# A change to a kernel

A Trainium2 kernel in raw Bass. Each change is traced through the code before it is run; then its result is given, and at the end why.

## The inputs

From the reference program:

~~~python
D_MODEL = 1024
BATCH = 1
SEQ = 512
DEPTH = 2
N_A = DEPTH // 2
N_B = DEPTH - N_A
HG_DK = 128
HG_HEADS = D_MODEL // HG_DK
HG_DV = D_MODEL // HG_HEADS
HG_WIDTH = HG_HEADS * HG_DK
HG_VWIDTH = HG_HEADS * HG_DV
HG_CHUNK = 64
ATT_HD = 64
ATT_QH = D_MODEL // ATT_HD
ATT_KVH = 4
ATT_G = ATT_QH // ATT_KVH
WINDOW = 128
FFN_HIDDEN = -(-8 * D_MODEL // (3 * 256)) * 256
PLE_DIM = 256
DEEPNORM_ALPHA = (2.0 * DEPTH) ** 0.25
DEEPNORM_BETA = (8.0 * DEPTH) ** -0.25
LN_EPS = 1e-5
RMS_EPS = 1e-6
kernel_name = 'yoco_hgrn2_swa_sink_alibi_deepnorm'
_drawn_inputs = setup_inputs
def setup_inputs(seed: int = 0) -> dict:
    key = jax.random.key(seed)
    ks = jax.random.split(key, 24)
    D = D_MODEL
    nrm = lambda k, shape, scale: jax.random.normal(k, shape, jnp.float32) * scale
    kvd = ATT_KVH * ATT_HD
    qd = ATT_QH * ATT_HD
    return {
        'x': nrm(ks[0], (BATCH, SEQ, D), 1.0),
        'p': nrm(ks[1], (DEPTH, BATCH, SEQ, PLE_DIM), 1.0),
        'a_w_in': jnp.concatenate([
            nrm(ks[2], (N_A, D, 2 * HG_WIDTH), D ** -0.5),
            nrm(ks[3], (N_A, D, HG_VWIDTH), D ** -0.5 * DEEPNORM_BETA),
            nrm(ks[4], (N_A, D, HG_VWIDTH), D ** -0.5)], axis=-1),
        'a_lower_bound': nrm(ks[5], (N_A + 1, HG_WIDTH), 0.5),
        'a_norm_gain': 1.0 + nrm(ks[6], (N_A, HG_DV), 0.05),
        'a_w_out': nrm(ks[7], (N_A, HG_VWIDTH, D), HG_VWIDTH ** -0.5 * DEEPNORM_BETA),
        'kv_w': jnp.concatenate([
            nrm(ks[8], (D, kvd), D ** -0.5),
            nrm(ks[9], (D, kvd), D ** -0.5 * DEEPNORM_BETA)], axis=-1),
        'kv_b': nrm(ks[10], (2 * kvd,), 0.02),
        'b_w_q': nrm(ks[11], (N_B, D, qd), D ** -0.5),
        'b_b_q': nrm(ks[12], (N_B, qd), 0.02),
        'b_sinks': nrm(ks[13], (N_B, ATT_QH), 1.0),
        'b_w_out': nrm(ks[14], (N_B, qd, D), qd ** -0.5 * DEEPNORM_BETA),
        'b_b_out': nrm(ks[15], (N_B, D), 0.02),
        'ffn_w_gate_up': nrm(ks[16], (DEPTH, D, 2 * FFN_HIDDEN), D ** -0.5),
        'ffn_w_down': nrm(ks[17], (DEPTH, FFN_HIDDEN, D), FFN_HIDDEN ** -0.5 * DEEPNORM_BETA),
        'ple_w_up': nrm(ks[18], (DEPTH, PLE_DIM, D), PLE_DIM ** -0.5 * DEEPNORM_BETA),
        'ple_w_gate': nrm(ks[19], (DEPTH, D, D), D ** -0.5),
        'ple_b_gate': nrm(ks[20], (DEPTH, D), 0.02),
        'ln_gain': 1.0 + nrm(ks[21], (DEPTH, 3, D), 0.05),
        'ln_bias': nrm(ks[22], (DEPTH, 3, D), 0.02),
    }
def setup_inputs(seed=0):
    import zlib
    import numpy as np
    out = dict(_drawn_inputs(seed))
    spreads = {}
    factors = {'a_lower_bound': 4.652,
     'a_norm_gain': 5.055,
     'kv_b': 8.0,
     'b_b_q': 64.0,
     'b_sinks': 7.24,
     'b_b_out': 4.05,
     'ple_b_gate': 27.74}
    for name, (base, spread) in spreads.items():
        noise = np.random.default_rng([zlib.crc32(name.encode()), seed]).standard_normal(out[name].shape)
        drawn = base * np.exp(spread * noise) if base else spread * noise
        out[name] = __import__('jax').numpy.asarray(drawn.astype(out[name].dtype))
    for name, factor in factors.items():
        out[name] = (out[name] * factor).astype(out[name].dtype)
    return out
~~~

## The kernel

This version passes the check below. Parts that the changes do not touch are left out, as marked.

~~~python
from contextlib import ExitStack
import concourse.bass as bass
from concourse import mybir
F32 = mybir.dt.float32
F32R = mybir.dt.float32r
BF16 = mybir.dt.bfloat16
U16 = mybir.dt.uint16
ALU = mybir.AluOpType
ACT = mybir.ActivationFunctionType
AX_X = mybir.AxisListType.X
P = 128
def yoco_trunk(nc, x_in, p_in, a_w_in, a_lb, a_gain, a_w_out, kv_w, kv_b, w_q, b_q, sinks, w_o, b_o,
               w_gu, w_dn, w_up, w_gate, b_gate, ln_g, ln_b, out):
    S, D = x_in.shape[1:]
    NT = D // P
    TT = S // P
    HEADS = NT
    KVD = kv_w.shape[1] // 2
    KVH, HD = 4, 64
# ... lines 20 to 28 left out
    LEVELS = P.bit_length() - 1
    FT = F // P
    PARTS = [8, 8, FT - 16]
# ... lines 32 to 37 left out
    R_HG = 0
    R_WO = R_HG + HEADS
    at = R_WO + NT // 4
# ... lines 41 to 56 left out
    M_HG, M_GU, M_AT = 0, [[8, 16, 24], [38, 46, 54]], 30
    with ExitStack() as ctx:
# ... lines 59 to 66 left out
        mid_hi = sb("mid_hi", [P, NT, S], F32R)
        mid_lo = sb("mid_lo", [P, NT, S], F32R)
# ... lines 69 to 77 left out
        vec = sb("vec", [P, 160])
        lbs = sb("lbs", [P, 3, HEADS])
# ... lines 80 to 87 left out
        q_t, f_t, k_raw, k_dec, q_dec, g_t = (carve(S) for _ in range(6))
# ... lines 89 to 93 left out
        tot = [f_t] + [carve(S >> l) for l in range(1, LEVELS + 1)]
        o_sq, o_row, o_rms, o_inv, o_n, o_g = (carve(S) for _ in range(6))
        eye_m = carve(S // 2).bitcast(BF16)
        lvl_m = [carve(S // 4).bitcast(BF16) for _ in range(LEVELS)]
# ... lines 98 to 120 left out
        C_LB = C_PG + LAYERS * NT
        C_NG = C_LB + 2 * NT
        N_ALL = C_NG + 1
# ... lines 124 to 135 left out
        mid_ready = sem("mid_ready")
        sq_r, sf_r, sn_r, sg_r, vt_r = (sem(n) for n in ("sig_q", "sig_f", "sig_n", "sig_g", "v_copied"))
        q_r, f_r, k_r, g_r = (sem(n) for n in ("q_ready", "forget_ready", "k_ready", "gate_ready"))
        kd0_r, kd_r, qd_r, tot_r = (sem(n) for n in ("kdec_begun", "kdec_ready", "qdec_ready", "totals"))
        pe_vtr, vrow_r, pe_diag, pe_lvl, a_r = (sem(n) for n in
# ... lines 141 to 143 left out
        osq_r, orow_r, pe_ms, rms_r, oinv_r, on_r, og_r, oh_r = (
# ... lines 145 to 162 left out
        def freed(r):
            return r - (HEADS - 1)
        def x_before(n):
            return NT + 2 * NT * n
        def half(hf):
            return slice(hf * HALF, (hf + 1) * HALF)
        def f32(ap):
            return ap.bitcast(F32)
# ... lines 171 to 178 left out
        def _(sp):
# ... lines 180 to 190 left out
            sp.dma_start(vec_rows[C_LB - N_A:C_NG - N_A, 1, :], a_lb.rearrange("l (t p) -> (l t) p", p=P)
                         ).then_inc(vecs_landed, 16)
            sp.dma_start(vec_rows[C_NG - N_A:N_ALL - N_A, 1, :], a_gain).then_inc(vecs_landed, 16)
            sp.dma_start(x_rows, x_in.rearrange("b (t p) d -> p (b t) d", p=P)).then_inc(rows_landed, 16)
            def load(r, par, u, src, kt):
                s = 2 * par + u
                if not (isinstance(r, int) and r == 0):
# ... lines 198 to 200 left out
            def tile_of(w, n, k0, kt):
                return w[k0 * P:(k0 + kt) * P, bass.ds(n, P)].rearrange("(k p) n -> p k n", p=P)
# ... lines 203 to 212 left out
            with sp.Fori(1, HEADS) as h:
                head_units(h)
            square(R_WO, a_w_out[0])
            for layer in range(LAYERS):
# ... lines 217 to 225 left out
                for part, n in enumerate(PARTS):
                    with sp.Fori(0, n // 2) as i:
# ... lines 228 to 248 left out
        def _(pool):
# ... lines 250 to 256 left out
            for l in range(LEVELS):
                pool.memset(lvl_m[l], 1.0).then_inc(masks, 1)
            pool.wait_ge(masks, 1 + LEVELS)
            pool.affine_select(out=eye_m, in_=eye_m, compare_op=ALU.not_equal, fill=1.0, base=0,
                               pattern=[[0, TT], [-1, P]], channel_multiplier=1).then_inc(masks, 1)
            for l in range(LEVELS):
# ... lines 263 to 265 left out
            pool.wait_ge(masks, 2 + 2 * LEVELS)
            for l in range(LEVELS):
# ... lines 268 to 270 left out
            def head(h):
                pool.wait_ge(k_r, h + 1)
                if not isinstance(h, int):
                    pool.wait_ge(pe_kt, h)
                    pool.wait_ge(st_r, 3 * h)
                for l in range(LEVELS):
                    if l == 0:
                        pool.wait_ge(f_r, h + 1)
                    else:
                        pool.wait_ge(tot_r, LEVELS * h + l)
                    pair = tot[l].rearrange("p (b two) -> p b two", two=2)
                    pool.tensor_tensor(tot[l + 1], pair[:, :, 0], pair[:, :, 1], ALU.mult).then_inc(tot_r, 1)
                    if l == 0:
                        pool.tensor_copy(k_dec, k_raw).then_inc(kd0_r, 1)
            head(0)
            with pool.Fori(1, HEADS) as h:
                head(h)
            def centre(n):
                for hf in range(2):
                    pool.wait_ge(mean_r, 2 * n + hf + 1)
                    for k in range(NT):
                        pool.tensor_tensor(x[:, k, half(hf)], x[:, k, half(hf)], mean[:, half(hf)], ALU.subtract
# ... lines 293 to 312 left out
        def _(act):
            def split_hi(r, par, kt):
                for u in range(2):
                    s = 2 * par + u
                    act.wait_ge(w_landed[s], 16 * (r + 1))
                    if kt > NT:
                        layer = R_PLE.index(r if r in R_PLE else r - 1)
                        act.wait_ge(up_landed[s], 16 * (2 * layer + r - R_PLE[layer] + 1))
                    if not (isinstance(r, int) and r == 0):
                        act.wait_ge(unit_done, 4 * r + 2 * par - 2)
                    act.activation(w_hi[:, s, 0:kt * P], w_raw[:, s, 0:kt * P], ACT.Copy).then_inc(w_hi_ready, 1)
            split_hi(0, 0, NT)
            act.wait_ge(lb_ready, 1)
            act.activation(lbs[:, 0, :], lbs[:, 2, :], ACT.Sigmoid).then_inc(lb_ready, 1)
            for k in range(NT):
                act.wait_ge(x_f32, k + 1)
                act.activation(x_hi[:, k, :], x[:, k, :], ACT.Copy).then_inc(x_hi_ready, 1)
            def embedding_hi(layer):
                for k in range(PT):
                    act.wait_ge(turned, 1 + NT + PT * layer + k + 1)
                    act.activation(pe_hi[:, k, :], bank[:, 4 + k, :], ACT.Copy).then_inc(p_hi_ready, 1)
            embedding_hi(0)
            def project(i):
                act.wait_ge(unit_done, 4 * i + 2)
                act.activation(s_q, bank[:, 0, :], ACT.Sigmoid).then_inc(sq_r, 1)
                act.activation(s_f, bank[:, 1, :], ACT.Sigmoid).then_inc(sf_r, 1)
                act.activation(s_n, bank[:, 1, :], ACT.Sigmoid, scale=-1.0).then_inc(sn_r, 1)
            def project_vg(i):
                act.wait_ge(unit_done, 4 * i + 4)
                act.activation(v_t, bank[:, 2, :], ACT.Copy).then_inc(vt_r, 1)
                act.activation(s_g, bank[:, 3, :], ACT.Sigmoid).then_inc(sg_r, 1)
            def keys(h):
                act.wait_ge(pe_kt, h + 1)
                act.activation(kd_row[:, :, :], bank[:, 6, 0:3 * P].rearrange("p (c k) -> p c k", c=3), ACT.Copy
                               ).then_inc(kt_r, 1)
            def readout(h):
                act.wait_ge(pe_o, h + 1)
                act.activation(o_sq, bank[:, 6, :], ACT.Square).then_inc(osq_r, 1)
                act.activation(o_row, bank[:, 6, :], ACT.Copy).then_inc(orow_r, 1)
                act.wait_ge(pe_ms, h + 1)
                act.activation(o_rms, bank[:, 7, :], ACT.Sqrt, bias=eps_rms).then_inc(rms_r, 1)
            def mixed(h):
                act.wait_ge(og_r, h + 1)
                act.activation(mid_hi[:, bass.ds(h, 1), :].rearrange("p a s -> p (a s)"), o_g, ACT.Copy
                               ).then_inc(oh_r, 1)
            eps_rms = vec[:, N_ALL:N_ALL + 1]
            split_hi(0, 1, NT)
# ... lines 360 to 367 stand in the diff
                project(i)
                keys(i - 1)
                readout(i - 1)
# ... lines 371 to 378 stand in the diff
            def squares(n, r, par):
                pp = 2 * r + par
                if pp == NT // 2 - 1:
                    act.activation(vec[0:1, N_ALL + 1 + n:N_ALL + 2 + n], eps_rms[0:1, :], ACT.Sqrt)
                for u in range(2 if pp < NT // 2 - 1 else 1):
                    j = 2 * pp + u
                    act.wait_ge(y_r, (NT + 1) * n + j + 1)
                    if pp == 1:
                        act.wait_ge(sumsq_r, 6 * n + 1)
                    elif pp > 1:
                        act.wait_ge(sumsq_r, 6 * n + 2 * pp - 2 + u)
                    act.activation(sq[u], x[:, j, :], ACT.Square).then_inc(sq_done, 1)
            def norm(n, take_half=None):
                def last_square(hf):
                    if take_half is not None:
                        take_half(hf)
                    act.wait_ge(y_r, (NT + 1) * n + NT + hf)
                    if hf == 0:
                        act.wait_ge(sumsq_r, 6 * n + 5)
                    act.activation(sq[1][:, half(hf)], x[:, NT - 1, half(hf)], ACT.Square).then_inc(sq_done, 1)
                def deviation(hf):
                    act.wait_ge(mean_r, 2 * n + hf + 1)
                    act.activation(mean_sq[:, half(hf)], mean[:, half(hf)], ACT.Square).then_inc(msq_r, 1)
                    act.wait_ge(var_r, 4 * n + 2 * hf + 2)
                    act.activation(rstd[:, half(hf)], var[:, half(hf)], ACT.Sqrt).then_inc(std_r, 1)
                def apply(hf, ks):
                    for k in ks:
                        c = NT * n + k
                        done = x_before(n) + NT * hf + k + 1
                        act.wait_ge(nrm_r, 2 * NT * n + NT * hf + k + 1)
                        act.activation(x[:, k, half(hf)], x[:, k, half(hf)], ACT.Identity,
                                       scale=vec[:, C_G + c:C_G + c + 1], bias=vec[:, C_B + c:C_B + c + 1]
                                       ).then_inc(x_f32, 1)
                        if n < 3 * LAYERS - 1:
                            act.wait_ge(x_f32, done)
                            act.activation(x_hi[:, k, half(hf)], x[:, k, half(hf)], ACT.Copy
                                           ).then_inc(x_hi_ready, 1)
                last_square(0)
                deviation(0)
                last_square(1)
                apply(0, range(3))
# ... lines 420 to 430 left out
            def hidden(layer, part, i, par):
# ... lines 432 to 436 left out
                act.activation(mid_hi[:, bass.ds(2 * i + par, 1), :].rearrange("p a s -> p (a s)"), hid[par],
# ... lines 438 to 444 left out
            def gate(layer, i, par):
# ... lines 446 to 448 left out
                for u in range(2):
# ... lines 450 to 454 left out
                    act.activation(act_t[u], bank[:, 2 * par + u, :], ACT.Sigmoid, bias=vec[:, c:c + 1]
                                   ).then_inc(gate_r, 1)
            rounds(R_WO, 2, NT, NT, lambda i, par: squares(0, i, par), begun=True)
            norm(0)
            for layer in range(LAYERS):
                if layer == 1:
# ... lines 461 to 463 left out
                    for u in range(2):
                        for side in range(2):
                            at_ = slice(HD * side, HD * side + HD)
                            ins = act.activation(k_pad[at_, 2 * u + side, WIN:], bank[at_, u, :], ACT.Identity,
                                                 bias=vec[at_, C_KV + u:C_KV + u + 1])
# ... lines 469 to 471 left out
                    for u in range(2):
                        act.activation(v_cols[:, u, :], bank[:, 2 + u, :], ACT.Identity,
                                       bias=vec[:, C_KV + 2 + u:C_KV + 3 + u]
                                       ).then_inc(bank_free[1] if u else v_w, 1)
                    for n in range(QH + 3):
# ... lines 477 to 494 left out
                        if n >= 3 and (n - 3) % 2 == 1:
                            t = (n - 3) // 2
                            act.wait_ge(pv_done, 2 * t + 2)
                            act.activation(mid_hi[:, t, :], bank[:, 6, :], ACT.Copy).then_inc(ohi_r, 1)
                    def project_out(i, par):
                        r = R_AO + i
                        for u in range(2):
# ... lines 502 to 507 left out
                            act.activation(act_t[u], bank[:, 2 * par + u, :], ACT.Identity,
                                           bias=vec[:, C_BO + j:C_BO + j + 1]).then_inc(biased, 1)
                        squares(3, i, par)
                    def project_last(hf):
                        if hf == 0:
                            act.wait_ge(y_r, (NT + 1) * 3 + NT - 2)
                        last_tile(act_t[1], hf, R_AO + 1, 3, ACT.Identity, vec[:, C_BO + NT - 1:C_BO + NT]
# ... lines 515 to 518 left out
                for part, n in enumerate(PARTS):
# ... lines 520 to 525 left out
                    with act.Fori(0, n // 2 - 1) as i:
                        gate_up(i, NT)
                    gate_up(n // 2 - 1, n)
                    last = part == len(PARTS) - 1
                    rounds(R_DN[layer][part], 2, n, KMAX if last else NT,
                           lambda i, par: squares(3 * layer + 1, i, par) if last else None)
# ... lines 532 to 535 left out
                def gate_last(hf):
                    c = C_PG + NT * layer + NT - 1
                    last_tile(act_t[1], hf, R_PLE[layer] + 1, 3 * layer + 2, ACT.Sigmoid, vec[:, c:c + 1]
# ... lines 539 to 542 left out
        def _(dve):
            def split_lo(r, par, kt):
                for u in range(2):
                    s = 2 * par + u
                    dve.wait_ge(w_hi_ready, 4 * r + s + 1)
                    dve.tensor_tensor(w_lo[:, s, 0:kt * P], w_raw[:, s, 0:kt * P], f32(w_hi[:, s, 0:kt * P]),
                                      ALU.subtract).then_inc(w_lo_ready, 1)
            dve.memset(vec[:, N_ALL:N_ALL + 1], 1e-6)
            dve.wait_ge(turned, 1)
            dve.tensor_copy(vec[:, 0:N_A], bank[:, 4, 0:N_A])
            dve.tensor_copy(vec[:, N_A:N_ALL], bank[:, 4, P:P + N_ALL - N_A]).then_inc(turn_read, 1)
            dve.wait_ge(turn_read, 1)
            dve.tensor_tensor(lbs[:, 2, :], vec[:, C_LB:C_LB + NT], vec[:, C_LB + NT:C_LB + 2 * NT], ALU.subtract
                              ).then_inc(lb_ready, 1)
            for k in range(NT):
                dve.wait_ge(turned, 2 + k)
                dve.tensor_copy(x[:, k, :], bank[:, 4 + (k + 1) % 4, :]).then_inc(x_f32, 1)
                dve.wait_ge(x_hi_ready, k + 1)
                dve.tensor_tensor(x_lo[:, k, :], x[:, k, :], f32(x_hi[:, k, :]), ALU.subtract).then_inc(x_ready, 1)
            split_lo(0, 0, NT)
            dve.wait_ge(lb_ready, 2)
            dve.tensor_scalar(lbs[:, 1, :], lbs[:, 0, :], -1.0, 1.0, ALU.mult, ALU.add).then_inc(lb_ready, 1)
            def embedding_lo(layer):
                for k in range(PT):
                    dve.wait_ge(p_hi_ready, PT * layer + k + 1)
                    dve.tensor_tensor(pe_lo[:, k, :], bank[:, 4 + k, :], f32(pe_hi[:, k, :]), ALU.subtract
                                      ).then_inc(p_lo_ready, 1)
            embedding_lo(0)
            dve.memset(a_mat, 0.0).then_inc(a_r, 1)
            dve.wait_ge(lb_ready, 3)
            def project(i):
                dve.wait_ge(sq_r, i + 1)
                dve.scalar_tensor_tensor(q_t, bank[:, 0, :], QSCALE, s_q, ALU.mult, ALU.mult).then_inc(q_r, 1)
                dve.wait_ge(sf_r, i + 1)
                dve.tensor_scalar(f_t, s_f, lbs[:, 1, bass.ds(i, 1)], lbs[:, 0, bass.ds(i, 1)], ALU.mult, ALU.add
                                  ).then_inc(f_r, 1)
                dve.wait_ge(sn_r, i + 1)
                dve.tensor_scalar(k_raw, s_n, lbs[:, 1, bass.ds(i, 1)], None, ALU.mult).then_inc(k_r, 1)
            def gate_of(i):
                dve.wait_ge(sg_r, i + 1)
                dve.tensor_tensor(g_t, bank[:, 3, :], s_g, ALU.mult).then_inc(g_r, 1)
            def query(i):
# ... lines 585 to 591 stand in the diff
                dve.wait_ge(kd0_r, h + 1)
                for l in range(LEVELS):
                    dve.wait_ge(pe_lvl, LEVELS * h + l + 1)
                    dve.wait_ge(a_r, (LEVELS + 1) * h + l + 2)
                    if l:
                        dve.wait_ge(tot_r, LEVELS * h + l)
                        dve.wait_ge(kd_r, LEVELS * h + l)
                    dve.wait_ge(qd_r, (LEVELS + 1) * h + l + 1)
                    dve.tensor_tensor(second(q_dec, l), second(q_dec, l), totals(l, 0), ALU.mult).then_inc(qd_r, 1)
                    dve.tensor_tensor(first(k_dec, l), first(k_dec, l), totals(l, 1), ALU.mult).then_inc(kd_r, 1)
# ... lines 602 to 607 stand in the diff
                term = bank[:, 7, 0:3 * P].rearrange("p (c v) -> p c v", c=3)
                dve.tensor_copy(state[:, 0, :], term[:, 0, :]).then_inc(st_r, 1)
                for c in (1, 2):
# ... lines 611 to 654 stand in the diff
                us = range(2 if pp < NT // 2 - 1 else 1)
                dve.wait_ge(y_r, (NT + 1) * n + j + len(us))
                if pp == 0:
                    dve.tensor_tensor(sum_y, x[:, 0, :], x[:, 1, :], ALU.add).then_inc(sumy_r, 1)
                    dve.wait_ge(sq_done, (NT + 1) * n + 2)
                    dve.tensor_tensor(sum_sq, sq[0], sq[1], ALU.add).then_inc(sumsq_r, 1)
                else:
                    for u in us:
                        dve.wait_ge(sumy_r, 6 * n + 2 * pp - 1 + u)
                        dve.tensor_tensor(sum_y, sum_y, x[:, j + u, :], ALU.add).then_inc(sumy_r, 1)
                    for u in us:
                        dve.wait_ge(sq_done, (NT + 1) * n + j + u + 1)
                        dve.wait_ge(sumsq_r, 6 * n + 2 * pp - 1 + u)
                        dve.tensor_tensor(sum_sq, sum_sq, sq[u], ALU.add).then_inc(sumsq_r, 1)
            def free_bank(par):
                dve.engine_nop().then_inc(bank_free[par], 1)
            def norm(n, take_half):
                def moments(hf):
                    at_ = half(hf)
                    dve.wait_ge(stat_mm, 2 * n + hf + 1)
                    dve.tensor_copy(mean[:, at_], bank[:, 6 + hf, 0:HALF]).then_inc(mean_r, 1)
                    dve.wait_ge(msq_r, 2 * n + hf + 1)
                    dve.tensor_tensor(var[:, at_], bank[:, 6 + hf, HALF:S], mean_sq[:, at_], ALU.subtract
                                      ).then_inc(var_r, 1)
                    dve.wait_ge(var_r, 4 * n + 2 * hf + 1)
                    dve.tensor_scalar(var[:, at_], var[:, at_], 0.0, 1e-5, ALU.max, ALU.add).then_inc(var_r, 1)
                def invert(hf):
                    dve.wait_ge(std_r, 2 * n + hf + 1)
                    dve.reciprocal(rstd[:, half(hf)], rstd[:, half(hf)]).then_inc(rstd_r, 1)
                    dve.wait_ge(rstd_r, 2 * n + hf + 1)
                def low(hf, k):
                    if n < 3 * LAYERS - 1:
                        dve.wait_ge(x_hi_ready, x_before(n) + NT * hf + k + 1)
                        dve.tensor_tensor(x_lo[:, k, half(hf)], x[:, k, half(hf)], f32(x_hi[:, k, half(hf)]),
                                          ALU.subtract).then_inc(x_ready, 1)
                def scale(hf, k):
                    dve.wait_ge(cen_r, 2 * NT * n + NT * hf + k + 1)
                    dve.tensor_tensor(x[:, k, half(hf)], x[:, k, half(hf)], rstd[:, half(hf)], ALU.mult
                                      ).then_inc(nrm_r, 1)
                take_half(0)
                moments(0)
# ... lines 696 to 712 left out
            def rounds(r0, n, kt, next_kt, take, begun=False):
                for i in range(n):
                    if i or not begun:
                        split_lo(r0 + i, 1, kt)
                    take(i, 0)
                    if next_kt is not None or i < n - 1:
                        split_lo(r0 + i + 1, 0, kt if i < n - 1 else next_kt)
                    take(i, 1)
            def add_to_stream(n, r0, scale, final):
                def take(i, par):
                    r = r0 + i
                    for u in range(2):
# ... lines 725 to 728 left out
                        ins = dve.scalar_tensor_tensor(x[:, j, :], x[:, j, :], scale, bank[:, 2 * par + u, :],
                                                       ALU.mult, ALU.add)
# ... lines 731 to 739 left out
            def add_half(n, r, scale):
                def take(hf):
# ... lines 742 to 745 left out
                    at_ = x[:, NT - 1, half(hf)]
                    dve.scalar_tensor_tensor(at_, at_, scale, bank[:, 3 if hf == 0 else 0, 0:HALF],
                                             ALU.mult, ALU.add).then_inc(y_r, 1)
                return take
            def hidden(layer, part, i, par):
# ... lines 751 to 753 left out
                dve.tensor_tensor(hid[par], bank[:, 2 * par + 1, :], act_t[par], ALU.mult
                                  ).then_inc(bank_free[par], 1)
                dve.wait_ge(hhi_r[layer], n + 1)
                at_ = bass.ds(2 * i + par, 1)
                dve.tensor_tensor(mid_lo[:, at_, :].rearrange("p a s -> p (a s)"), hid[par],
                                  f32(mid_hi[:, at_, :]).rearrange("p a s -> p (a s)"), ALU.subtract
                                  ).then_inc(mid_ready, 1)
            rounds(R_WO, 2, NT, NT, add_to_stream(0, R_WO, ALPHA, True), begun=True)
            norm(0, add_half(0, R_WO + 1, ALPHA))
            for layer in range(LAYERS):
                if layer == 1:
                    split_lo(R_KV, 1, NT)
# ... lines 766 to 771 left out
                    split_lo(R_Q, 0, NT)
# ... lines 773 to 778 left out
                    def query_tile(j):
                        dve.wait_ge(unit_done, 4 * R_Q + j + 1)
                        dve.tensor_scalar(q_s[j % 2], bank[:, 7, :], vec[:, C_BQ + j:C_BQ + j + 1], ASCALE,
                                          ALU.add, ALU.mult).then_inc(q_ok, 1)
# ... lines 783 to 785 left out
                    for n in range(QH + 3):
                        b = n % 2
                        if n in SPLIT_AT:
                            split_lo(R_Q + SPLIT_AT[n] // 2, SPLIT_AT[n] % 2, NT)
                        if n < QH:
# ... lines 791 to 794 left out
                            dve.scalar_tensor_tensor(scores[b].rearrange("p b s -> p (b s)"), dist, -slope,
                                                     bank[:, 2 * b:2 * b + 2, :].rearrange("p a s -> p (a s)"),
                                                     ALU.mult, ALU.add).then_inc(sc_r, 1)
# ... lines 798 to 800 left out
                            dve.tensor_scalar(stat[:, b, 1, :], stat[:, b, 0, :], sink[:, n:n + 1], -1.0,
                                              ALU.max, ALU.mult).then_inc(nmx_r, 1)
# ... lines 803 to 808 left out
                        if 1 <= n <= QH:
# ... lines 810 to 814 left out
                            dve.reciprocal(stat[:, c, 4, :], stat[:, c, 3, :]).then_inc(rden_r, 1)
                            dve.wait_ge(rden_r, m + 1)
                            for blk in range(TT):
                                ins = dve.tensor_scalar(scores[c][:, blk, :], scores[c][:, blk, :],
                                                        stat[:, c, 4, blk:blk + 1], None, ALU.mult)
                            ins.then_inc(p_r, 1)
                        if n >= 3 and (n - 3) % 2 == 1:
                            t = (n - 3) // 2
                            dve.wait_ge(ohi_r, t + 1)
                            dve.tensor_tensor(mid_lo[:, t, :], bank[:, 6, :], f32(mid_hi[:, t, :]),
                                              ALU.subtract).then_inc(mid_ready, 1)
                        if n % 2 == 0 and n // 2 + 1 < NT:
                            query_tile(n // 2 + 1)
                    def project_out(i, par):
                        for u in range(2):
# ... lines 830 to 833 left out
                            dve.scalar_tensor_tensor(x[:, j, :], x[:, j, :], ALPHA, act_t[u], ALU.mult, ALU.add
# ... lines 835 to 838 left out
                    def project_last(hf):
                        dve.wait_ge(biased, NT + hf)
                        at_ = x[:, NT - 1, half(hf)]
                        dve.scalar_tensor_tensor(at_, at_, ALPHA, act_t[1][:, half(hf)], ALU.mult, ALU.add
# ... lines 843 to 846 left out
                for part, n in enumerate(PARTS):
                    r = R_GU[layer][part]
                    def gate_up(i, next_kt):
                        split_lo(r + i, 1, NT)
                        hidden(layer, part, i, 0)
                        split_lo(r + i + 1, 0, next_kt)
                        hidden(layer, part, i, 1)
                    with dve.Fori(0, n // 2 - 1) as i:
                        gate_up(i, NT)
                    gate_up(n // 2 - 1, n)
                    last = part == len(PARTS) - 1
                    rounds(R_DN[layer][part], 2, n, KMAX if last else NT,
                           add_to_stream(3 * layer + 1, R_DN[layer][part], ALPHA if part == 0 else 1.0, last))
                norm(3 * layer + 1, add_half(3 * layer + 1, R_DN[layer][-1] + 1, 1.0))
                def embed(i, par):
                    for u in range(2):
# ... lines 863 to 866 left out
                        ins = dve.tensor_tensor(hid[u], bank[:, 4 + u, :], act_t[u], ALU.mult)
# ... lines 868 to 873 left out
                    for u in range(2):
# ... lines 875 to 877 left out
                        dve.scalar_tensor_tensor(x[:, j, :], x[:, j, :], ALPHA, hid[u], ALU.mult, ALU.add
                                                 ).then_inc(y_r, 1)
                    sums(3 * layer + 2, i, par)
                def embed_last(hf):
                    dve.wait_ge(gate_r, (NT + 1) * layer + NT + hf)
                    dve.tensor_tensor(hid[1][:, half(hf)], bank[:, 5 if hf == 0 else 1, 0:HALF],
                                      act_t[1][:, half(hf)], ALU.mult).then_inc(up_r, 1)
                    dve.wait_ge(up_r, 3 * layer + 2 + hf)
                    at_ = x[:, NT - 1, half(hf)]
                    dve.scalar_tensor_tensor(at_, at_, ALPHA, hid[1][:, half(hf)], ALU.mult, ALU.add
# ... lines 888 to 895 left out
        def _(pe):
            def product(to, s, k, hi, lo, start, stop):
                cols = slice(k * P, (k + 1) * P)
# ... lines 899 to 901 left out
            def free(r, par, taken=None):
                if taken is not None:
                    pe.wait_ge(taken, r)
                elif not isinstance(r, int) or r > 0:
                    pe.wait_ge(bank_free[par], freed(r))
            def pair(r, par, kt, hi, lo, ready, base, also=None, taken=None, ks=None):
                for k in range(kt) if ks is None else ks:
                    if k == 0:
                        free(r, par, taken)
                    if ready is not None:
                        pe.wait_ge(ready, base + k + 1)
                    for u in range(2):
                        s = 2 * par + u
                        if k == 0:
                            pe.wait_ge(w_lo_ready, 4 * r + s + 1)
                        ins = product(bank[:, s, :], s, k, hi[:, k, :], lo[:, k, :], k == 0, k == kt - 1)
                        if k == kt - 1:
                            ins.then_inc(unit_done, 1)
                    if also is not None:
                        also(k)
# ... lines 922 to 937 left out
            def statistics(n, hf):
                at_, to = half(hf), bank[:, 6 + hf, :]
                pe.wait_ge(sumy_r, 6 * n + 6)
                pe.matmul(to[:, 0:HALF], ones_d[:, :], sum_y[:, at_], start=True, stop=False)
                pe.wait_ge(y_r, (NT + 1) * n + NT + hf)
                pe.matmul(to[:, 0:HALF], ones_d[:, :], x[:, NT - 1, at_], start=False, stop=True)
                pe.wait_ge(sumsq_r, 6 * n + 6)
                pe.matmul(to[:, HALF:S], ones_d[:, :], sum_sq[:, at_], start=True, stop=False)
                pe.wait_ge(sq_done, (NT + 1) * n + NT + hf)
                pe.matmul(to[:, HALF:S], ones_d[:, :], sq[1][:, at_], start=False, stop=True
                          ).then_inc(stat_mm, 1)
            def closing(r, kt, hi, lo, ready, base, n, up=False):
                whole = slice(0, S)
# ... lines 951 to 1002 left out
            def recur(h, step):
                if step == 1:
# ... lines 1005 to 1008 left out
                    pe.wait_ge(k_r, h + 1)
                    pe.wait_ge(q_r, h + 1)
                    for c in range(TT):
                        at_ = slice(c * P, (c + 1) * P)
                        ins = pe.matmul(bank[:, 7, at_], k_raw[:, at_], q_t[:, at_], start=True, stop=True)
                    ins.then_inc(pe_diag, 1)
                elif 2 <= step <= LEVELS + 1:
                    l = step - 2
                    pe.wait_ge(qd_r, (LEVELS + 1) * h + l + 1)
                    if l == 0:
                        pe.wait_ge(kd0_r, h + 1)
                    else:
                        pe.wait_ge(kd_r, LEVELS * h + l)
                    pe.wait_ge(a_r, (LEVELS + 1) * h + (l + 1 if l >= 2 else 1))
                    for c in range(TT):
                        at_ = slice(c * P, (c + 1) * P)
                        ins = pe.matmul(bank[:, 4 + l % 2, c * 64:(c + 1) * 64].rearrange(
                            "p (b r) -> p b r", r=1 << l), k_dec[:, at_], second(q_dec[:, at_], l),
                            start=True, stop=True)
                    ins.then_inc(pe_lvl, 1)
                elif step == LEVELS + 2:
                    pe.wait_ge(kd_r, LEVELS * h + LEVELS)
                    pe.wait_ge(vrow_r, h + 1)
                    for c in range(3):
                        ins = pe.transpose(bank[:, 6, c * P:(c + 1) * P], k_dec[:, c * P:(c + 1) * P], ident[:, :])
                    ins.then_inc(pe_kt, 1)
                elif step == LEVELS + 4:
                    pe.wait_ge(kt_r, h + 1)
                    pe.wait_ge(a_r, (LEVELS + 1) * h + 2)
                    for c in range(3):
                        ins = pe.matmul(bank[:, 7, c * P:(c + 1) * P], kd_row[:, c, :], v_row[:, c, :],
                                        start=True, stop=True)
                    ins.then_inc(pe_ds, 1)
                elif step == LEVELS + 6:
                    pe.wait_ge(a_r, (LEVELS + 1) * (h + 1) + 1)
                    pe.wait_ge(qd_r, (LEVELS + 1) * (h + 1))
                    pe.wait_ge(st_r, 3 * h + 3)
                    for c in range(TT):
                        at_ = slice(c * P, (c + 1) * P)
                        ins = pe.matmul(bank[:, 6, at_], v_row[:, c, :], a_mat[:, at_], start=True, stop=c == 0)
                        if c:
                            ins = pe.matmul(bank[:, 6, at_], state[:, c - 1, :], q_dec[:, at_],
                                            start=False, stop=True)
                    ins.then_inc(pe_o, 1)
                elif step == LEVELS + 7:
                    pe.wait_ge(osq_r, h + 1)
                    pe.matmul(bank[:, 7, :], ones_v[:, :], o_sq, start=True, stop=True).then_inc(pe_ms, 1)
            pair(0, 0, NT, x_hi, x_lo, x_ready, 0)
            pair(0, 1, NT, x_hi, x_lo, x_ready, 0)
            with pe.Fori(1, HEADS) as i:
                h = i - 1
# ... lines 1060 to 1067 stand in the diff
            def rounds(r0, n, kt, hi, lo, ready, base):
                if n:
                    with pe.Fori(r0, r0 + n) as r:
                        pair(r, 0, kt, hi, lo, ready, base)
                        pair(r, 1, kt, hi, lo, ready, base)
            pair(R_WO + 1, 0, NT, mid_hi, mid_lo, None, 0)
            closing(R_WO + 1, NT, mid_hi, mid_lo, None, 0, 0)
            for layer in range(LAYERS):
                if layer == 1:
                    opening(R_KV, 2)
                    pair(R_KV, 1, NT, x_hi, x_lo, None, 0)
                    pe.wait_ge(v_w, 1)
                    pe.wait_ge(bank_free[1], freed(R_KV + 1))
                    for blk in range(TT):
                        for u in range(2):
                            at_ = (blk % 2) * KVD + u * P
                            ins = pe.transpose(bank[:, 4 + blk // 2, at_:at_ + P],
                                               v_cols[:, u, blk * P:(blk + 1) * P], ident[:, :])
                    ins.then_inc(v_turn, 1)
                    def query_tile(j, ks):
                        for k in ks:
                            if k == 0:
                                pe.wait_ge(w_lo_ready, 4 * R_Q + j + 1)
                                if j:
                                    pe.wait_ge(q_ok, j)
                            ins = product(bank[:, 7, :], j % 4, k, x_hi[:, k, :], x_lo[:, k, :],
                                          k == 0, k == NT - 1)
                        if NT - 1 in ks:
                            ins.then_inc(unit_done, 1)
                    def scores_of(n):
                        b, g = n % 2, n // G
                        rows = slice(HD * (n % 2), HD * (n % 2) + HD)
                        pe.wait_ge(q_ok, n // 2 + 1)
                        if n == 0:
                            pe.wait_ge(k_ok, KVH)
                        if n >= 2:
                            pe.wait_ge(sc_r, n - 1)
                        for blk in range(TT):
                            ins = pe.matmul(bank[:, 2 * b + blk // 2, (blk % 2) * 2 * WIN:(blk % 2 + 1) * 2 * WIN],
                                            q_s[n // 2 % 2][rows, blk * P:(blk + 1) * P],
                                            k_pad[rows, g, blk * WIN:(blk + 2) * WIN], start=True, stop=True)
                        ins.then_inc(s_done, 1)
# ... lines 1110 to 1112 left out
                    scores_of(0)
                    for n in range(QH + 2):
                        if n + 1 < QH:
                            scores_of(n + 1)
                        if 1 <= n <= QH:
# ... lines 1118 to 1124 left out
                            for blk in range(TT):
                                for side in range(2):
                                    at_ = (blk % 2) * 2 * P + side * P
                                    ins = pe.transpose(bank[:, 4 + blk // 2, at_:at_ + P],
# ... lines 1129 to 1133 left out
                        if 2 <= n:
                            m = n - 2
                            kvh, t = m // G, m // 2
                            rows = slice(HD * (m % 2), HD * (m % 2) + HD)
                            vs = slice(HD * kvh, HD * kvh + HD)
                            pe.wait_ge(pta_r, m + 1)
                            pe.wait_ge(ptb_r, m + 1)
                            if t >= 1:
                                pe.wait_ge(mid_ready, M_AT + t)
# ... lines 1143 to 1149 left out
                    rounds(R_AO, 1, NT, mid_hi, mid_lo, mid_ready, M_AT)
                    pair(R_AO + 1, 0, NT, mid_hi, mid_lo, None, 0)
                    closing(R_AO + 1, NT, mid_hi, mid_lo, None, 0, 3)
                for part, n in enumerate(PARTS):
                    r = R_GU[layer][part]
                    if part == 0:
                        opening(r, 3 * layer)
                        pair(r, 1, NT, x_hi, x_lo, None, 0)
                    rounds(r + (part == 0), n // 2 - (part == 0), NT, x_hi, x_lo, None, 0)
                    r, base = R_DN[layer][part], M_GU[layer][part]
                    if part < len(PARTS) - 1:
                        rounds(r, 2, n, mid_hi, mid_lo, mid_ready, base)
                    else:
                        rounds(r, 1, n, mid_hi, mid_lo, mid_ready, base)
                        pair(r + 1, 0, n, mid_hi, mid_lo, None, 0)
                        closing(r + 1, n, mid_hi, mid_lo, None, 0, 3 * layer + 1)
                n = 3 * layer + 2
                for pp in range(NT // 2 - 1):
# ... lines 1168 to 1179 left out
                    for u in range(2):
                        up_product(bank[:, 4 + u, :], 2 * par + u, slice(0, S)).then_inc(unit_done, 1)
# ... lines 1182 to 1209 left out
~~~

## The check

Each version is built for the chip and then run in the instruction-level simulator with its race detector on. The run must end, and the outputs must be finite and agree with the reference within bounds. A version can fail by a data race, a semaphore race, a deadlock, NaN or inf, wrong values, a read of memory that it has not written, or a refusal by the build. The simulator fills memory that was never written with NaN and refuses most reads of bytes that still belong to an earlier tile.

## Change 1, to the kernel above

~~~diff
--- before.py
+++ after.py
@@ -360,8 +360,10 @@
             split_hi(1, 0, NT)
             project(0)
             project_vg(0)
-            with act.Fori(1, HEADS) as i:
+            def head(i):
                 split_hi(i, 1, NT)
+                if not (isinstance(i, int) and i == 1):
+                    mixed(i - 2)
                 split_hi(i + 1, 0, NT)
                 act.wait_ge(q_r, i)
                 act.wait_ge(k_r, i)
@@ -371,8 +373,11 @@
                 act.wait_ge(pe_vtr, i)
                 act.wait_ge(g_r, i)
                 project_vg(i)
-                mixed(i - 1)
+            head(1)
+            with act.Fori(2, HEADS) as i:
+                head(i)
             split_hi(R_WO, 1, NT)
+            mixed(HEADS - 2)
             keys(HEADS - 1)
             readout(HEADS - 1)
             mixed(HEADS - 1)
@@ -585,7 +590,7 @@
                 dve.wait_ge(q_r, i + 1)
                 dve.wait_ge(f_r, i + 1)
                 dve.tensor_tensor(q_dec, q_t, f_t, ALU.mult).then_inc(qd_r, 1)
-            def scores_of(h):
+            def scores_of(h, read_before):
                 dve.wait_ge(pe_diag, h + 1)
                 dve.tensor_copy(v_row[:, :, :].rearrange("p c v -> p (c v)"), bank[:, 6, :]).then_inc(vrow_r, 1)
                 dve.copy_predicated(a_mat, eye_m.bitcast(U16), bank[:, 7, :]).then_inc(a_r, 1)
@@ -602,6 +607,10 @@
                     shape = "p (b r) -> p b r"
                     dve.copy_predicated(second(a_mat, l), lvl_m[l].bitcast(U16).rearrange(shape, r=1 << l),
                                         bank[:, 4 + l % 2, 0:S // 2].rearrange(shape, r=1 << l)).then_inc(a_r, 1)
+                    if read_before:
+                        readout(h - 1, l)
+                    if l == 0:
+                        gate_of(h)
             def states(h):
                 dve.wait_ge(pe_ds, h + 1)
                 dve.wait_ge(tot_r, LEVELS * h + LEVELS)
@@ -611,44 +620,54 @@
                     dve.wait_ge(st_r, 3 * h + c)
                     dve.scalar_tensor_tensor(state[:, c, :], state[:, c - 1, :], tot[LEVELS][:, c:c + 1],
                                              term[:, c, :], ALU.mult, ALU.add).then_inc(st_r, 1)
-            def readout(h):
-                dve.wait_ge(rms_r, h + 1)
-                dve.reciprocal(o_inv, o_rms).then_inc(oinv_r, 1)
-                dve.wait_ge(oinv_r, h + 1)
-                dve.tensor_tensor(o_n, o_row, o_inv, ALU.mult).then_inc(on_r, 1)
-                dve.wait_ge(on_r, h + 1)
-                dve.scalar_tensor_tensor(o_g, o_n, vec[:, C_NG:C_NG + 1], g_t, ALU.mult, ALU.mult
-                                         ).then_inc(og_r, 1)
-                dve.wait_ge(oh_r, h + 1)
-                at_ = bass.ds(h, 1)
-                dve.tensor_tensor(mid_lo[:, at_, :].rearrange("p a s -> p (a s)"), o_g,
-                                  f32(mid_hi[:, at_, :]).rearrange("p a s -> p (a s)"), ALU.subtract
-                                  ).then_inc(mid_ready, 1)
+            def gated(h):
+                dve.wait_ge(orow_r, h + 1)
+                dve.wait_ge(g_r, h + 1)
+                dve.scalar_tensor_tensor(o_n, o_row, vec[:, C_NG:C_NG + 1], g_t, ALU.mult, ALU.mult
+                                         ).then_inc(on_r, 1)
+            def readout(h, piece):
+                if 1 <= piece <= 4:
+                    if piece == 1:
+                        dve.wait_ge(rms_r, h + 1)
+                    at_ = slice((piece - 1) * P, piece * P)
+                    dve.reciprocal(o_inv[:, at_], o_rms[:, at_]).then_inc(oinv_r, 1)
+                elif piece == 5:
+                    dve.wait_ge(oinv_r, 4 * h + 4)
+                    dve.wait_ge(on_r, h + 1)
+                    dve.tensor_tensor(o_g, o_n, o_inv, ALU.mult).then_inc(og_r, 1)
+                elif piece == 6:
+                    dve.wait_ge(oh_r, h + 1)
+                    at_ = bass.ds(h, 1)
+                    dve.tensor_tensor(mid_lo[:, at_, :].rearrange("p a s -> p (a s)"), o_g,
+                                      f32(mid_hi[:, at_, :]).rearrange("p a s -> p (a s)"), ALU.subtract
+                                      ).then_inc(mid_ready, 1)
             split_lo(0, 1, NT)
             dve.wait_ge(masks, 2 + 3 * LEVELS)
             split_lo(1, 0, NT)
             project(0)
             query(0)
-            gate_of(0)
-            with dve.Fori(1, HEADS) as i:
+            def head(i):
                 split_lo(i, 1, NT)
-                scores_of(i - 1)
+                scores_of(i - 1, not (isinstance(i, int) and i == 1))
                 split_lo(i + 1, 0, NT)
-                dve.wait_ge(pe_diag, i)
                 project(i)
                 states(i - 1)
                 dve.wait_ge(pe_o, i)
                 query(i)
-                readout(i - 1)
-                gate_of(i)
+                gated(i - 1)
+            head(1)
+            with dve.Fori(2, HEADS) as i:
+                head(i)
             dve.wait_ge(k_r, HEADS)
             dve.engine_nop().then_inc(bank_free[0], 1)
+            split_lo(R_WO, 1, NT)
+            scores_of(HEADS - 1, True)
             dve.wait_ge(g_r, HEADS)
             dve.engine_nop().then_inc(bank_free[1], 1)
-            split_lo(R_WO, 1, NT)
-            scores_of(HEADS - 1)
             states(HEADS - 1)
-            readout(HEADS - 1)
+            gated(HEADS - 1)
+            for piece in range(LEVELS):
+                readout(HEADS - 1, piece)
             def sums(n, i, par):
                 pp = 2 * i + par
                 j = 2 * pp
@@ -1060,8 +1079,11 @@
                 pair(i, 0, NT, x_hi, x_lo, None, 0, lambda k: recur(h, k), k_r)
                 pair(i, 1, NT, x_hi, x_lo, None, 0, lambda k: recur(h, NT + k), g_r)
             last = HEADS - 1
-            pair(R_WO, 0, NT, mid_hi, mid_lo, mid_ready, M_HG, lambda k: recur(last, k), ks=range(last))
-            pair(R_WO, 1, NT, mid_hi, mid_lo, mid_ready, M_HG, lambda k: recur(last, last + k), ks=range(last))
+            steps = [(0, range(last - 1), 0), (1, range(last - 1), last - 1), (0, [last - 1], last - 1),
+                     (1, [last - 1], last)]
+            for par, ks, first_step in steps:
+                pair(R_WO, par, NT, mid_hi, mid_lo, mid_ready, M_HG, lambda k: recur(last, first_step + k),
+                     (k_r, g_r)[par], ks)
             recur(last, 2 * last)
             pair(R_WO, 0, NT, mid_hi, mid_lo, mid_ready, M_HG, ks=[last])
             pair(R_WO, 1, NT, mid_hi, mid_lo, mid_ready, M_HG, ks=[last])
~~~

### Trace

1. Hunks in diff order.
 - ACT loop: body becomes `head(i)`. `mixed` moves between the two `split_hi` calls, one head later (`mixed(i - 2)`), with `head(1)` peeled and `mixed(HEADS - 2)` added after the loop. Touches o_g, mid_hi, og_r, oh_r.
 - DVE `scores_of(h, read_before)`: each level may run `readout(h - 1, l)`; level 0 runs `gate_of(h)`. Touches bank 3, s_g, g_t, g_r.
 - DVE `readout` is split: `gated` (o_row, gain, g_t into o_n, on_r), pieces 1-4 (reciprocals of 128 columns, oinv_r now 4 per head), piece 5 (o_g, og_r), piece 6 (mid_lo, mid_ready).
 - DVE head: `wait_ge(pe_diag, i)` is dropped, `gated(i - 1)` ends the body, and the tail is reordered around the bank_free nops.
 - PE tail: `steps` replaces the two R_WO pairs and passes taken = k_r or g_r.

2. Constants: HEADS = NT = 8, LEVELS = 7, TT = 4, S = 512. PE steps for a head: 1 diag, 2-8 levels 0-6, 9 key transposes, 11 states, 13 output, 14 mean square. In iteration i, steps 0-7 ride `pair(i,0)` and 8-15 ride `pair(i,1)`, with h = i-1.

3. Trip i = 1. ACT runs `split_hi(1,1)`, no mixed, `split_hi(2,0)`. DVE runs `split_lo(1,1)` and `scores_of(0, False)`. At l = 0 `gate_of(0)` waits sg_r 1, given by `project_vg(0)` before the loop, and raises g_r to 1. Can `pair(1,1)` stall on g_r 1? That needs only pe_lvl 1, which PE issues at step 2 inside `pair(1,0)`, so the gate comes through before PE needs it.

4. Middle trip i = 4. ACT `split_hi(4,1)` waits unit_done 16, then `mixed(2)` waits og_r 3. DVE reaches piece 5 of head 2 at l = 5, after pe_lvl 27, which is PE step 7 on `pair(4,0)`. That pair needs k_r 4 and w_lo from iteration 3. Piece 6 at l = 6 waits oh_r 3 and pe_lvl 28; step 8 needs g_r 4 (l = 0 of this same loop) and the w_lo from `split_lo(4,1)`, already issued. ACT's `split_hi(5,0)`, unit_done 18, follows, and DVE asks for it only after `scores_of`. No wait points back to a later instruction.

5. Rest of i = 4: ACT `project(4)` feeds DVE `project(4)`; `keys(3)` waits pe_kt 4 (step 9, needs kd_r 28, raised at l = 6); step 11 needs kt_r 4; `states(3)` gives st_r 12; step 13 gives pe_o 4. DVE `query(4)`, then `gated(3)` waits orow_r 4 and g_r 4. ACT `readout(3)` waits pe_ms 4, step 14, which needs only osq_r 4. `project_vg(4)` waits pe_vtr 4, g_r 4 and unit_done 20, all reachable.

6. Do o_row and o_rms survive until the later reads? o_row of head 2 is read by `gated(2)` at the end of DVE trip 3; o_rms of head 2 by pieces 1-4 in trip 4. ACT overwrites both in `readout(3)`, after `mixed(2)` in its own order. That waited og_r 3, incremented by piece 5, itself behind `dve.wait_ge(oinv_r, 4 * h + 4)` (12) and `dve.wait_ge(on_r, h + 1)`. So both reads are finished.

7. o_g: piece 5 of head 2 overwrites head 1's value. ACT's read of head 1 finished, since piece 6 of head 1 waited oh_r 2. o_n: `gated(3)` writes after piece 6 of head 2, whose oh_r wait follows og_r. o_inv: next write at piece 1 a trip later, equally behind. The read-after-write on one engine has its waits: oinv_r and on_r before piece 5, oh_r before piece 6.

8. g_t: `gate_of(3)` in trip 4 overwrites what `gated(2)` read in trip 3. Both are on DVE, with many instructions between; the Trainium skill's VectorE page says that the next op does not start until the pipe empties, and DVE's own wait for `a_r` 26 at l = 0, raised by head 3's diagonal `copy_predicated`, which is issued after `gated(2)`, stands before `gate_of(3)`, so the read precedes the write. Its warning concerns read-after-write, and `gated` waits g_r for that. s_g is rewritten by `project_vg(4)` only after g_r 4.

9. Banks 2 and 3: `gate_of(3)` reads bank 3 in trip 4 while PE works in banks 0, 1, 4 and 5. PE's next write of 2 and 3 is `pair(4,1)`, which waits g_r 4. The skill's PSUM rule forbids two engines in one bank and quadrant together, and that wait separates them. ACT's reads of banks 2 and 3 come before sg_r 4, which g_r 4 contains.

10. Banks 6 and 7: ACT reads o and the mean square there; step 1 of the next head rewrites them. Its waits at lines 1005-1008 are left out. ACT still issues `project_vg` after `readout`, and `pe_vtr`, `rms_r` and `orow_r` keep their counts; nothing moved weakens an ordering through vt_r. DVE's o_row and o_rms reads are SBUF.

11. Dropped `wait_ge(pe_diag, i)`: it guarded q_t and k_raw before `project(i)`. `scores_of(i-1)` opens with `dve.wait_ge(pe_diag, h + 1)`, value i, earlier on the same queue. Redundant.

12. PE tail with last = 7: (0, 0-5, 0) runs steps 0-5; (1, 0-5, 6) runs 6-11; (0, [6], 6) runs 12; (1, [6], 7) runs 13; then `recur(last, 14)`. Every step appears once, and the lambda is used while first_step holds its value. The first two entries need mid_ready up to 6: heads 0-5, whose last piece 6 ran in trip 7. k = 6 needs mid_ready 7, head 6, produced in `scores_of(7, True)`.

13. Could that stall? `split_lo(8,1)` precedes `scores_of(7, True)`, and ACT has done `split_hi(8,1)` at unit_done 32. PE waits k_r 8, then g_r 8 from level 0 after step 2. Piece 5 of head 6 needs pe_lvl 55 (wait 54 at l = 5 is enough, correcting that number: 7·7+6 = 55, step 7). Step 7 is in the second entry, after g_r 8. Then `mixed(6)`, piece 6 with step 8, `keys(7)`, step 11, `states(7)`, step 13 follow. The bank_free nops still add one each, with later freed counts unchanged; bank_free[1]'s nop waits an already reached g_r 8.

14. Final head: `gated(7)` after orow_r 8; pieces 0-6, where 1 waits rms_r 8 from step 14, 5 waits oinv_r 32, 6 waits oh_r 8 from `mixed(7)`. PE k = 7 then gets mid_ready 8, so M_GU's base 8 holds.

15. Values: o_row·gain·g_t then ·o_inv is the same product; the four slices cover 0-511. The three operands are SBUF fp32 on DVE, a legal form as before. Register expressions such as `4 * h + 4` and `bass.ds(h, 1)` resemble existing ones.

16. Weighing: no fault is found. The riskiest new access is ACT overwriting o_rms while DVE reads it a trip later, closed by `act.wait_ge(og_r, h + 1)` in `mixed(i - 2)` ahead of `readout(i - 1)`. The forecast is that the version should pass, with the unseen step 1 waits as the remaining doubt.

Verdict before the run: it passes the check (chance of passing: 88 in 100).

### Result

The version passed the check.

## Why change 1 passed

A near version deadlocked:

~~~text
DeadlockException: Deadlock detected!
simulate(): machine quiescent with 26 timeline(s) still parked — deadlock:
  core 0 I-2923: parked on SemWait { wait: SyncWait { sync_type: semaphore, id: 146, ant_name: Some("level_done"), wait_mode: sem_ge_imm, wait_value: Some(54), wait_reg: None }, receive_overhead_ns: 11 }
  core 0 I-5359: parked on SemWait { wait: SyncWait { sync_type: semaphore, id: 112, ant_name: Some("bank_free1"), wait_mode: sem_ge_imm, wait_value: Some(1), wait_reg: None }, receive_overhead_ns: 12 }
[cut]
~~~

From that version to this one:

~~~diff
--- before.py
+++ after.py
@@ -610,5 +610,5 @@
                     if read_before:
                         readout(h - 1, l)
-                    if l == 4:
+                    if l == 0:
                         gate_of(h)
             def states(h):
@@ -627,8 +627,8 @@
                                          ).then_inc(on_r, 1)
             def readout(h, piece):
-                if piece < 4:
-                    if piece == 0:
+                if 1 <= piece <= 4:
+                    if piece == 1:
                         dve.wait_ge(rms_r, h + 1)
-                    at_ = slice(piece * P, (piece + 1) * P)
+                    at_ = slice((piece - 1) * P, piece * P)
                     dve.reciprocal(o_inv[:, at_], o_rms[:, at_]).then_inc(oinv_r, 1)
                 elif piece == 5:
@@ -1083,5 +1083,6 @@
                      (1, [last - 1], last)]
             for par, ks, first_step in steps:
-                pair(R_WO, par, NT, mid_hi, mid_lo, mid_ready, M_HG, lambda k: recur(last, first_step + k), ks=ks)
+                pair(R_WO, par, NT, mid_hi, mid_lo, mid_ready, M_HG, lambda k: recur(last, first_step + k),
+                     (k_r, g_r)[par], ks)
             recur(last, 2 * last)
             pair(R_WO, 0, NT, mid_hi, mid_lo, mid_ready, M_HG, ks=[last])
~~~

The risk was the tail, where PE must enter banks 2 and 3 for `R_WO` in the middle of head 7's recurrence. The second entry of `steps` runs `recur` steps 6 to 11. `pair` calls `free` at k = 0, before `also(k)` issues step 6, which makes the `pe_lvl` increment for l = 4.

In the near version no `taken` was passed, so `free` waited `bank_free[1]` for `freed(8)` = 8 - 7 = 1. The DVE nop giving that 1 is queued after `scores_of(HEADS - 1, True)`, which at l = 4 waits `pe_lvl` for 7·7 + 5 = 54. Each waits on the other. The message shows these two waits, `level_done` at 54 and `bank_free1` at 1; it names no engines, so pairing them with DVE and PE is likely rather than stated.

Now `(k_r, g_r)[par]` makes PE wait `g_r` 8 instead. `if l == 0: gate_of(h)` raises it after `pe_lvl` 50, which is step 2 in the first entry. With the gate left at l == 4, `g_r` 8 would also sit behind step 6, so both edits matter (that mix was not run). The earlier passing kernel issued both nops before `scores_of(HEADS - 1)`. The rule is the code's own queue and semaphore order.

On a chip. No chip run of this version is shown, and a pass in the simulator leaves that open.

The trace in hindsight. The forecast was right. Step 13 decided it: `g_r` 8 comes from level 0 after step 2, before the entry holding steps 6 to 11. Step 12's split of the steps is exact.

Step 13 is false at "wait 54 at l = 5 is enough": l = 5 waits 55, and 54 belongs to l = 4; the same line then gives 55. Step 8 is false at "the next op does not start until the pipe empties": the VectorE page adds that a next op that is not held starts earlier. The in-order DVE queue and the later `a_r` waits carry that point.

Step 10 rested on left-out lines around step 1; the pass settles that doubt for the simulator only.

To carry over. When a bank-release signal is queued behind a loop that itself waits on the other engine's steps, check which of those steps lie after the bank wait. Take the release from the operation that finishes reading the bank, and place it before the first such step.
